# A change to a kernel

A Trainium2 kernel in Tile for eight cores. Each change is traced through the code before it is run; then its result is given, and at the end why.

## The inputs

From the reference program:

~~~python
D_MODEL = 2048
BATCH = 1
SEQ = 512
DEPTH = 1
N_META = 16
EPS = 1e-6
MLA_HEADS = 16
Q_LORA = 512
KV_LORA = 512
QK_NOPE = 128
QK_ROPE = 64
V_HEAD = 128
ROPE_THETA = 10000.0
Q_BLOCK = 128
SSM_WIDTH = 1024
SSM_GROUP = 16
SSM_GROUPS = SSM_WIDTH // SSM_GROUP
SSM_STATE = 64
DT_MIN = 1e-3
DT_MAX = 1e-1
N_BRANCH = 2
D_FF = -(-8 * D_MODEL // (3 * 256)) * 256
OFF_Q = Q_LORA
OFF_KV = OFF_Q + KV_LORA
OFF_KR = OFF_KV + QK_ROPE
OFF_U = OFF_KR + SSM_WIDTH
IN_WIDTH = OFF_U + N_BRANCH * D_MODEL
kernel_name = "hybrid_mla_s5_gated_block"
~~~

## The kernel

This version passes the check below. Parts that the changes do not touch are left out, as marked.

~~~python
import math
import numpy as np
import concourse.bass as bass
from concourse import mybir
AF = mybir.ActivationFunctionType
ALU = mybir.AluOpType
AX = mybir.AxisListType
BF = mybir.dt.bfloat16
HF = mybir.dt.float16
F32 = mybir.dt.float32
ALL = ("core_a", "core_b", "hbm")
GROUPS = [list(range(8))]
D = 2048
T = 528
NT = 512
NM = 16
EPS = 1e-6
OFF_KR = 1024
OFF_U = 1088
OFF_G = 2112
FF = 704
NC = 132
INV2PI = 0.15915494309189535
TWOPI = 6.283185
MAGIC = 12582912.0
NEG = -1.0e30
# ... lines 27 to 48 left out
class Arena:
    def __init__(self, pool, limit):
        self.pool, self.limit, self.used = pool, limit, []
    def __call__(self, name, shape, dtype, life):
# ... lines 53 to 63 left out
        return self.pool.tile(shape, dtype, name=name, tag=name, offset=off)
def _host_tables():
    half = 32
    freqs = (10000.0 ** (-np.arange(half, dtype=np.float32) / half)).astype(np.float32)
    ang = np.arange(T, dtype=np.float32)[:, None] * freqs[None, :]
    c, s = np.cos(ang).T, np.sin(ang).T
    cos = np.concatenate([c, c, c, c], 0)
    sin = np.concatenate([-s, s, -s, s], 0)
    return np.concatenate([cos, sin], 1).astype(np.float16)
ORDERED = {mybir.EngineType.PE, mybir.EngineType.DVE, mybir.EngineType.Activation, mybir.EngineType.Pool}
def kernel(tc, ins, outs):
    with tc.manual_schedule(engines=ORDERED):
        _body(tc, ins, outs)
def _body(tc, ins, outs):
    nc = tc.nc
    out = outs[0]
    V, S, G, PE = nc.vector, nc.scalar, nc.gpsimd, nc.tensor
    pid = nc.partition_id()
    streams = [0]
    def gather(dst, src, pattern="R p f -> S p R f"):
        streams[0] += 1
        with tc.collective(replica_groups=GROUPS, shared_outs=[dst], sems=1, stream=f"s{streams[0] % 4}") as cc:
            (recv,) = cc.sems
            inc = cc.remote_dma_broadcast_einops(dst, src, remote_sem=recv, repeat=pattern)
            cc.wait_inc(recv, inc, acquire=[dst])
    def after(dma, inst):
        tc.add_manual_dep(dma.ins, inst.ins.name,
                          mybir.DependencyInfo(mybir.DependencyClass.Sync, mybir.DependencyReason.DATA), reason="order of loads")
    with tc.sbuf_pool(name="sb", bufs=1) as pool, tc.psum_pool(name="pp", bufs=1) as pp:
        al = Arena(pool, 207 * 1024)
        def P1(name="ps", dtype=F32, w=512):
            return pp.tile([128, w], dtype, tag="ps", bufs=4, name=name)
        def P2(name="ps2"):
            return pp.tile([128, 1024], F32, tag="ps2", bufs=2, name=name)
        gm = al("gm", [128, 128], BF, (0, 0))
        V.memset(gm[:], 0.0)
        ident = al("ident", [128, 128], BF, (0, 99))
        identf = al("identf", [128, 128], F32, (0, 1))
# ... lines 102 to 110 left out
        ones = al("ones", [128, 128], BF, (0, 99))
        V.memset(ones[:], 1.0)
        cst = al("cst", [128, 4], F32, (0, 99))
        for i, v in enumerate([EPS, -0.5 * math.log(192.0), 0.25 * TWOPI]):
            V.memset(cst[:, i:i + 1], v)
        c_eps, c_sc, c_q = cst[:, 0:1], cst[:, 1:2], cst[:, 2:3]
        w_in = ins["w_in"]
        xq = [al(f"xq{q}", [128, 4, 512], BF, (0, 0)) for q in range(4)]
        wqkv = [al(f"wqkv{q}", [128, 4, 128], BF, (0, 0)) for q in range(4)]
        def load_x(q):
            nc.sync.dma_start(out=xq[q][:], in_=ins["x"][0, :, 512 * q:512 * q + 512].rearrange("(i p) c -> p i c", p=128))
        def load_w(q):
            nc.sync.dma_start(out=wqkv[q][:], in_=w_in[0, 512 * q:512 * q + 512, bass.ds(pid * 128, 128)].rearrange("(k p) c -> p k c", p=128))
        for f, q in ((load_x, 0), (load_x, 1), (load_w, 0), (load_x, 2), (load_w, 1), (load_x, 3), (load_w, 2), (load_w, 3)):
            f(q)
        ms = al("ms", [128, 256], BF, (0, 0))
        nc.scalar.dma_start(out=ms[:], in_=ins["meta_tokens"][:, :].rearrange("t (s c) -> (t s) c", s=8))
        nc.scalar.dma_start(out=gm[0:16, :], in_=ins["norm_mix"][0, :].rearrange("(k p) -> k p", p=128))
        nc.scalar.dma_start(out=xm[0:NM, :], in_=ins["meta_tokens"][:, :])
        S.preload_act_table_set("natural_log_exp_and_others")
        wu = al("wu", [128, 16, 128], BF, (0, 2))
        for z in range(2):
            nc.sync.dma_start(out=wu[:, 8 * z:8 * z + 8], in_=w_in[0, 1024 * z:1024 * z + 1024, bass.ds(pid * 128 + OFF_U, 128)].rearrange("(k p) c -> p k c", p=128))
        gscr = nc.dram_tensor("gscr", [1024], BF)
        G.dma_start(out=gscr[0:512], in_=ins["norm_q"][0, :])
        G.dma_start(out=gscr[512:1024], in_=ins["norm_kv"][0, :])
        glat = al("glat", [128, 1], BF, (0, 1))
        G.dma_start(out=glat[:], in_=gscr[bass.ds(pid * 128, 128)].rearrange("(p o) -> p o", o=1))
        wkr = al("wkr", [128, 16, 64], BF, (0, 2))
        nc.sync.dma_start(out=wkr[:], in_=w_in[0, :, OFF_KR:OFF_U].rearrange("(k p) c -> p k c", p=128))
        L4 = (0, 4)
        lre = al("lre", [128, 4], BF, L4)
        lim = al("lim", [128, 4], BF, L4)
        lst = al("lst", [128, 4], BF, L4)
        for g2 in range(2):
            rows = slice(64 * g2, 64 * g2 + 64)
# ... lines 147 to 166 left out
        nc.sync.dma_start(out=rope[:], in_=ropetab[:].rearrange("p (a t) -> p a t", a=2)[:, :, NM:T])
        ropek = al("ropek", [128, 2, 66], HF, (0, 3))
        for a in range(2):
            nc.sync.dma_start(out=ropek[:, a, :], in_=ropetab[:, bass.ds(pid * 66 + a * T, 66)])
        selm = al("selm", [128, 16], F32, (0, 1))
        V.memset(selm[:], 1.0)
        G.affine_select(out=selm[:], in_=selm[:], compare_op=ALU.is_ge, fill=0.0, base=0, pattern=[[-8, 16]], channel_multiplier=1)
        G.affine_select(out=selm[:], in_=selm[:], compare_op=ALU.is_ge, fill=0.0, base=7, pattern=[[8, 16]], channel_multiplier=-1)
        tri = al("tri", [128, 128], BF, (0, 4))
        V.memset(tri[:], 0.0)
        G.affine_select(out=tri[:], in_=tri[:], compare_op=ALU.is_ge, fill=NEG, base=0,
                        pattern=[[-1, 128]], channel_multiplier=1)
        sel = al("sel", [8, 2], BF, (0, 3))
        V.memset(sel[:], 1.0)
        G.affine_select(out=sel[:, 0:1], in_=sel[:, 0:1], compare_op=ALU.is_gt, fill=0.0, base=4, pattern=[[0, 1]], channel_multiplier=-1)
        G.affine_select(out=sel[:, 1:2], in_=sel[:, 1:2], compare_op=ALU.is_ge, fill=0.0, base=-4, pattern=[[0, 1]], channel_multiplier=1)
        selb = al("selb", [8, 2, 128], BF, (0, 3))
        G.tensor_copy(selb[:], sel[:].unsqueeze(2).to_broadcast([8, 2, 128]))
        Wr = al("Wr", [128, 4, 7, 32], BF, L4)
        Wi = al("Wi", [128, 4, 7, 32], BF, L4)
        ctr = al("ctr", [128, 4, 32], BF, L4)
        cti = al("cti", [128, 4, 32], BF, L4)
        for t in (Wr, Wi, ctr, cti):
            G.memset(t[:], 0.0)
        qr = al("qr", [128, 2, NT], HF, (0, 4))
        G.memset(qr[:], 0.0)
        vv = al("vv", [128, 5, 256], BF, (0, 4))
        G.memset(vv[:, 4, :], 0.0)
        rv = al("rv", [128, 5], F32, (0, 3))
        G.memset(rv[:], 1.0)
        Pt_ = {}
        for t in range(8):
            i = t % 4
            Pt_[t] = al(f"P{t}", [128, (i + 2) * 128], BF, (0, 4))
            G.memset(Pt_[t][:, 144 + 128 * i:(i + 2) * 128], 0.0)
        pw = al("pw", [128, 8], F32, L4)
        for i, v in enumerate((1, 2, 3, 4, 3, 2, 1)):
            G.memset(pw[:, i:i + 1], float(v))
        cio = al("cio", [128, NC + 4], F32, L4)
        ioi = al("ioi", [128, NC], mybir.dt.int32, L4)
        G.iota(ioi[:], pattern=[[1, NC]], base=1, channel_multiplier=0)
        G.tensor_copy(cio[:, 0:NC], ioi[:])
        wps = P1("wps")
        for _ in range(6):
            PE.matmul(wps[:], lhsT=warm[:, 0:128], rhs=warm[:], start=True, stop=True)
        gps_ = P1("gmps", BF, 1024)
        PE.transpose(gps_[:, 0:128], gm[:], ident[:])
        gmf = al("gmf", [128, 16], F32, (0, 4))
        V.tensor_copy(gmf[:], gps_[:, 0:16])
        gmb = al("gmb", [128, 16], BF, (0, 2))
        V.tensor_copy(gmb[:], gps_[:, 0:16])
        xT = al("xT", [128, 16, T], BF, (0, 2))
        hT = al("hT", [128, 16, T], BF, (1, 4))
        ss = al("ss", [128, 4, 4], F32, (0, 1))
        ssm = al("ssm", [128, 1], F32, (0, 1))
        junk = al("junk", [128, 512], BF, (0, 1))
        junk2 = al("junk2", [128, 512], BF, (0, 1))
        lat_ps = P2("latps")
        wqg = []
        def lat_mm(k):
            for c in range(2):
                PE.matmul(lat_ps[:, 512 * c:512 * c + 264], lhsT=wqg[k // 4][:, k % 4, :], rhs=xT[:, k, 264 * c:264 * c + 264],
                          start=(k == 0), stop=(k == 15))
        def square(q, i):
            S.activation(junk[:], xq[q][:, i, :], AF.Square, accum_out=ss[:, i, q:q + 1])
        sst = al("sst", [128, 4], F32, (1, 1))
        for k in range(16):
            q, kk = divmod(k, 4)
            tp = P1("tp", BF, 1024)
            for i in range(4):
                PE.transpose(tp[:, 128 * i:128 * i + 128], xq[q][:, i, 128 * kk:128 * kk + 128], ident[:])
            if kk == 0:
                for i in range(3):
# ... lines 240 to 243 left out
            if k == 1:
                tm_ = P1("tpm", BF, 1024)
                for m in range(16):
                    PE.transpose(tm_[:, NM * m:NM * m + NM], xm[:, 128 * m:128 * m + 128], ident[:, 0:NM])
                V.tensor_copy(xT[:, :, 0:NM], tm_[:, 0:256].rearrange("p (k t) -> p k t", k=16))
            if kk == 0:
                t = al(f"wqg{q}", [128, 4, 128], HF, (0, 0))
                (V if q == 3 else G).tensor_tensor(t[:], wqkv[q][:], gmb[:, 4 * q:4 * q + 4].unsqueeze(2).to_broadcast([128, 4, 128]), ALU.mult)
                wqg.append(t)
            if kk == 1:
                V.scalar_tensor_tensor(junk2[:], xq[q][:, 3, :], 1.0, xq[q][:, 3, :], ALU.mult, ALU.mult, accum_out=ss[:, 3, q:q + 1])
            if k == 14:
                V.tensor_reduce(sst[:], ss[:], AX.X, ALU.add)
            if k >= 3:
                lat_mm(k - 3)
        ebm, eb = P1("ebm"), P1("eb")
        PE.matmul(ebm[:, 0:NM], lhsT=ssm[:, 0:1].to_broadcast([128, 128]), rhs=selm[:], start=True, stop=True)
        lat_mm(13)
        for i in range(4):
            PE.matmul(eb[:, 128 * i:128 * i + 128], lhsT=sst[:, i:i + 1].to_broadcast([128, 128]), rhs=identf[:], start=True, stop=True)
        lat_mm(14)
        lat_mm(15)
        def two(ap):
            return ap.rearrange("p (c n) -> p c n", c=2)
        wug = al("wug", [128, 16, 128], HF, (1, 2))
        for z in range(2):
            kz = slice(8 * z, 8 * z + 8)
            V.tensor_tensor(wug[:, kz], wu[:, kz], gmb[:, kz].unsqueeze(2).to_broadcast([128, 8, 128]), ALU.mult)
        u_ps = P2("ups")
        def u_mm(k):
            for c in range(2):
                PE.matmul(u_ps[:, 512 * c:512 * c + 264], lhsT=wug[:, k, :], rhs=xT[:, k, 264 * c:264 * c + 264],
                          start=(k == 0), stop=(k == 15))
        for k in range(8):
            u_mm(k)
        def tiny(name, w=4):
            return al(name, [128, w], F32, L4)
        lr, li, st = tiny("lr"), tiny("li"), tiny("st")
        lrs, ph, kk_, tau, tau4 = tiny("lrs"), tiny("ph"), tiny("kk"), tiny("tau"), tiny("tau4")
        tm, lm, mg = tiny("tm", 28), tiny("lm", 28), tiny("mg", 28)
        cs, rn = tiny("cs", 56), tiny("rn", 56)
        rn4 = tiny("rn4")
        rb = al("rb", [128, T], F32, (1, 4))
        lnt = al("lnt", [128, T], F32, (1, 3))
        S.activation(lnt[:, 0:NM], ebm[:, 0:NM], AF.Ln, bias=c_eps, scale=1.0 / D)
        S.activation(lnt[:, NM:T], eb[:], AF.Ln, bias=c_eps, scale=1.0 / D)
        S.activation(rb[:], lnt[:], AF.Exp, scale=-0.5)
        rb2 = al("rb2", [1, T], F32, (1, 1))
        latsq = al("latsq", [128, T], BF, (1, 1))
        latv = two(lat_ps[:])[:, :, 0:264]
        S.activation(two(latsq[:]), latv, AF.Square)
        S.activation(rb2[:], lnt[0:1, :], AF.Exp, scale=-1.0)
        S.activation(st[:], lst[:], AF.Exp)
        glatf = al("glatf", [128, 1], F32, (0, 1))
        V.tensor_copy(glatf[:], glat[:])
        mylat = al("mylat", [128, T], HF, (1, 1))
        mylat_i = V.scalar_tensor_tensor(two(mylat[:]), latv, glatf[:, 0:1], two(rb[:]), ALU.mult, ALU.mult)
        wkg = al("wkg", [128, 16, 128], HF, (1, 2))
        G.tensor_tensor(wkg[:, :, 0:64], wkr[:], gmb[:].unsqueeze(2).to_broadcast([128, 16, 64]), ALU.mult)
        G.tensor_copy(wkg[:, :, 64:96], wkg[:, :, 32:64])
        G.tensor_copy(wkg[:, :, 96:128], wkg[:, :, 0:32])
        lat = al("lat", [128, 8, T], HF, (1, 3))
        gather(lat[:], mylat[:])
        wqs = al("wqs", [128, 4, 128], BF, (0, 3))
        wqp = al("wqp", [128, 4, 128], BF, (0, 3))
        src5 = wq[:].rearrange("p k (h c) -> p k h c", h=2)
        dst5 = wqs[:].rearrange("p k (h c) -> p k h c", h=2)
        for k in range(4):
            G.tensor_copy(wqp[:, k, :].rearrange("p (h c) -> p h c", h=2), src5[:, k, :, 128:192])
            G.tensor_copy(dst5[:, k, :, 0:32], src5[:, k, :, 160:192])
            G.tensor_copy(dst5[:, k, :, 32:64], src5[:, k, :, 128:160])
        mypart = al("mypart", [1, 2, T], BF, (1, 1))
        mpf = al("mpf", [1, T], F32, (1, 1))
        for c in range(2):
            sq_ps = P1("sqps")
            PE.matmul(sq_ps[:, 0:264], lhsT=ones[:], rhs=latsq[:, 264 * c:264 * c + 264], start=True, stop=True)
            V.tensor_tensor(mpf[:, 264 * c:264 * c + 264], sq_ps[0:1, 0:264], rb2[:, 264 * c:264 * c + 264], ALU.mult)
        V.tensor_copy(mypart[:, 0, :], mpf[:])
        V.tensor_tensor(mypart[:, 1, :], mpf[:], mypart[:, 0, :], ALU.subtract)
        part = al("part", [8, 2, T], BF, (1, 3))
        gather(part[:].rearrange("r a t -> r (a t)"), mypart[:].rearrange("o a t -> o (a t)"), "R p f -> S (R p) f")
        for k in range(8, 16):
            u_mm(k)
        for k in range(8):
            S.activation(hT[:, k, :], xT[:, k, :], AF.Copy, scale=gmf[:, k:k + 1])
        wkv = al("wkv", [128, 4, 512], BF, (1, 3))
        d = nc.sync.dma_start(out=wkv[:], in_=ins["w_kv_up"][0].rearrange("(k p) c -> p k c", p=128))
        after(d, mylat_i)
        kr_ps = P1("krps")
# ... lines 333 to 336 left out
        U = al("U", [128, 4, NC], BF, (2, 4))
# ... lines 338 to 341 left out
        V.tensor_tensor(kb[:], kr_ps[64:128, 0:66], ropek[64:128, 1, :], ALU.mult)
        V.tensor_tensor(ka[:], ka[:], kb[:], ALU.add)
        kmine_i = V.tensor_tensor(kmine[:], ka[:], rb[0:64, bass.ds(pid * 66, 66)], ALU.mult)
        krope = al("krope", [128, 8, 66], HF, (2, 4))
        gather(krope[0:64], kmine[:])
        wg = al("wg", [128, 2, 16, 256], BF, (1, 4))
        for b in range(2):
            d = nc.sync.dma_start(out=wg[:, b], in_=w_in[0, :, bass.ds(pid * 256 + OFF_G + b * D, 256)].rearrange("(k p) c -> p k c", p=128))
            after(d, kmine_i)
        wgu = [al(f"wgu{c}", [128, 4, 2 * FF], BF, ((4, 5, 5, 5)[c], 7)) for c in range(4)]
        def load_ffn(c, dep):
            t = wgu[c]
            rows = slice(512 * c, 512 * c + 512)
            g_, u_ = ins["w_ffn_gate"][0, rows, :], ins["w_ffn_up"][0, rows, :]
            for o, src in ((t[:, :, 0:FF], g_), (t[:, :, FF:FF + 64], u_[:, 640:704]), (t[:, :, FF + 64:2 * FF], u_[:, 0:640])):
                d = nc.sync.dma_start(out=o, in_=src.rearrange("(k p) c -> p k c", p=128))
                after(d, dep)
        krf = krope[:].rearrange("p r t -> p (r t)")
        for k in range(8, 12):
            G.tensor_scalar(hT[:, k, :], xT[:, k, :], gmf[:, k:k + 1], None, ALU.mult)
        def v4(ap, b):
            return ap.rearrange("p (j m) -> p j m", j=4)
        def bc(ap, m):
            return ap.unsqueeze(2).to_broadcast([128, 4, m])
        V.tensor_copy(lr[:], lre[:])
        V.tensor_copy(li[:], lim[:])
# ... lines 368 to 370 left out
        V.tensor_tensor(v4(lm[:], 7), bc(lrs[:], 7), m7, ALU.mult)
        S.activation(mg[:], lm[:], AF.Exp)
        V.tensor_scalar(kk_[:], ph[:], INV2PI, MAGIC, ALU.mult, ALU.add)
        V.tensor_scalar(kk_[:], kk_[:], MAGIC, None, ALU.subtract)
        for c in (6.28125, 1.9340515136718750e-03, 1.2556659146887157e-06):
            V.scalar_tensor_tensor(ph[:], kk_[:], -c, ph[:], ALU.mult, ALU.add)
        V.tensor_scalar(tau[:], ph[:], INV2PI, None, ALU.mult)
        V.tensor_scalar(tau4[:], tau[:], 4.0, None, ALU.mult)
        V.tensor_scalar(rn4[:], tau4[:], MAGIC, None, ALU.add)
        V.tensor_scalar(rn4[:], rn4[:], MAGIC, None, ALU.subtract)
        V.tensor_tensor(tau4[:], tau4[:], rn4[:], ALU.subtract)
        V.tensor_tensor(v4(tm[:], 7), bc(tau[:], 7), m7, ALU.mult)
        V.tensor_scalar(cs[:, 0:28], tm[:], 0.25, None, ALU.add)
        V.tensor_copy(cs[:, 28:56], tm[:])
        V.tensor_scalar(rn[:], cs[:], MAGIC, None, ALU.add)
        V.tensor_scalar(rn[:], rn[:], MAGIC, None, ALU.subtract)
        V.tensor_tensor(cs[:], cs[:], rn[:], ALU.subtract)
        for j in range(4):
            for t in range(4):
                (V, G)[t % 2].tensor_copy(U[32 * t:32 * t + 32, j, :], uT[32 * j:32 * j + 32, :].rearrange("p (c t) -> p c t", t=4)[:, :, t])
        EC = al("EC", [128, 4 * NC], BF, (1, 4))
        ES = al("ES", [128, 4 * NC], BF, (1, 4))
        tha = al("tha", [128, 4 * NC], F32, (1, 4))
        rnc = al("rnc", [128, 4 * NC], F32, (1, 4))
        rns = al("rns", [128, 4 * NC], F32, (1, 4))
        rho = al("rho", [128, 4, NC], F32, (1, 4))
        def s5_tables():
            V.tensor_tensor(v4(tha[:], NC), tau4[:].unsqueeze(2).to_broadcast([128, 4, NC]),
                            cio[:, 0:NC].unsqueeze(1).to_broadcast([128, 4, NC]), ALU.mult)
            for rr, a in ((rnc, 0.25), (rns, 0.0)):
                V.tensor_scalar(rr[:], tha[:], a, MAGIC, ALU.add, ALU.add)
                V.scalar_tensor_tensor(rr[:], rr[:], MAGIC, tha[:], ALU.subtract, ALU.subtract)
            V.tensor_copy(rho[:], v4(mg[:], 7)[:, :, 3:4].to_broadcast([128, 4, NC]))
            V.memset(rho[:, :, 0:1], 0.0)
        def s5_sin():
            S.activation(cs[:], cs[:], AF.Sin, scale=TWOPI)
            S.activation(EC[:], rnc[:], AF.Sin, scale=-TWOPI, bias=c_q)
            S.activation(ES[:], rns[:], AF.Sin, scale=-TWOPI)
            S.preload_act_table_set("natural_log_exp_and_others")
# ... lines 410 to 424 left out
        def s5_b0():
            G.tensor_tensor(den[:], lr[:], lr[:], ALU.mult)
            G.tensor_tensor(t1[:], li[:], li[:], ALU.mult)
            G.tensor_tensor(den[:], den[:], t1[:], ALU.add)
            V.reciprocal(den[:], den[:])
            G.tensor_copy(df[:], dbf[:])
# ... lines 431 to 483 left out
        def s5_wt():
            for i, w in enumerate((Wr, Wi)):
                tp = P1("wtp", BF, 1024)
                for j in range(4):
                    PE.transpose(tp[:, 128 * j:128 * j + 128], w[:, j, 0:4, :].rearrange("p i c -> p (i c)"), ident[:])
                S.activation(Wt[:, i].rearrange("p j c -> p (j c)"), tp[:, 0:512], AF.Copy)
# ... lines 490 to 498 left out
        LS = (3, 4)
# ... lines 500 to 504 left out
        def s5_inject():
            for i, dst in enumerate((wrb, wib)):
                ps = P2("wps2")
                for j in range(4):
                    o = 512 * (j // 2) + NC * (j % 2)
                    PE.matmul(ps[:, o:o + NC], lhsT=Wt[:, i, j, :], rhs=U[:, j, :], start=True, stop=True)
                S.activation(two(dst[:]), two(ps[:])[:, :, 0:264], AF.Copy)
        def scan_a():
            V.tensor_tensor(sa[:], wrb[:], EC[:], ALU.mult)
            V.tensor_tensor(sb[:], wib[:], ES[:], ALU.mult)
            V.tensor_tensor(sc[:], wib[:], EC[:], ALU.mult)
            V.tensor_tensor(sd[:], wrb[:], ES[:], ALU.mult)
            V.tensor_tensor(wr2[:], sa[:], sb[:], ALU.add)
            V.tensor_tensor(wi2[:], sc[:], sd[:], ALU.subtract)
        def scan_b(i):
            rf_ = rho[:].rearrange("p j c -> p (j c)")
            V.tensor_tensor_scan((wrb, wib)[i][:], rf_, (wr2, wi2)[i][:], 0.0, ALU.mult, ALU.add)
        def scan_c():
            V.tensor_tensor(sa[:], wrb[:], EC[:], ALU.mult)
            V.tensor_tensor(sb[:], wib[:], ES[:], ALU.mult)
            V.tensor_tensor(sc[:], wrb[:], ES[:], ALU.mult)
            V.tensor_tensor(sd[:], wib[:], EC[:], ALU.mult)
            V.tensor_tensor(Xr[:].rearrange("p j c -> p (j c)"), sa[:], sb[:], ALU.subtract)
            V.tensor_tensor(Xi[:].rearrange("p j c -> p (j c)"), sc[:], sd[:], ALU.add)
# ... lines 529 to 531 left out
        def s5_y():
            y_ps = P1("yps")
            for j in range(4):
                o = y_ps[:, 128 * j:128 * j + 128]
                PE.matmul(o, lhsT=Mt[:, j, :], rhs=U[:, j, 4:NC], start=True, stop=False)
                PE.matmul(o, lhsT=Vr[:, j].rearrange("p t c -> p (t c)"), rhs=Xr[:, j, 3:NC - 1], start=False, stop=False)
                PE.matmul(o, lhsT=Vi[:, j].rearrange("p t c -> p (t c)"), rhs=Xi[:, j, 3:NC - 1], start=False, stop=True)
            return y_ps
        def s5_out(y_ps):
            S.activation(gy[:], y_ps[:], AF.Gelu_apprx_tanh)
            for j in range(4):
                for t in range(4):
                    E = (G, V, S, V)[t]
# ... lines 545 to 550 left out
        def gate(n):
            bj, part_ = divmod(n, 2)
            b, j = divmod(bj, 2)
            if part_ == 0:
                gate_ps[bj] = P1("gps")
            ps = gate_ps[bj]
            for k in range(8 * part_, 8 * part_ + 8):
                PE.matmul(ps[:], lhsT=wg[:, b, k, 128 * j:128 * j + 128], rhs=hT[:, k, NM:T], start=(k == 0), stop=(k == 15))
        def gate_out(bj):
            V.tensor_tensor(zg[:, bj, :], gate_ps[bj][:], rb[:, NM:T], ALU.mult)
        rq = al("rq", [128, NT], HF, (3, 3))
        rqf = al("rqf", [128, NT], F32, (3, 3))
        rkv = al("rkv", [128, T], F32, (3, 3))
        lnk = al("lnk", [128, T], F32, (3, 3))
        cq = al("cq", [128, NT], HF, (3, 3))
        sq = al("sq", [128, NT], HF, (3, 3))
        qn = al("qn", [128, 2, NT], HF, (3, 4))
        kn = al("kn", [128, 2, T], HF, (3, 4))
        VT = [(128 * i, min(128 * i + 128, T)) for i in range(5)]
        def up_q(lhs):
            ps = P1("qps")
            for k in range(4):
                PE.matmul(ps[:], lhsT=lhs(k), rhs=lat[:, k, NM:T], start=(k == 0), stop=(k == 3))
            return ps
        def up_k(h):
            ps = P2("kps")
            for k in range(4):
                for c in range(2):
                    PE.matmul(ps[:, 512 * c:512 * c + 264], lhsT=wkv[:, k, 256 * h:256 * h + 128],
                              rhs=lat[:, 4 + k, 264 * c:264 * c + 264], start=(k == 0), stop=(k == 3))
            V.tensor_tensor(two(kn[:, h, :]), two(ps[:])[:, :, 0:264], two(rkv[:]), ALU.mult)
        wv = wkv[:].rearrange("p k (h c) -> p k h c", h=2)
        def up_v(i):
            a, b = VT[i]
            ps = P1("vps")
            for k in range(4):
                PE.matmul(ps[0:b - a, 0:256], lhsT=lat[:, 4 + k, a:b], rhs=wv[:, k, :, 128:256], start=(k == 0), stop=(k == 3))
            S.activation(vv[0:b - a, i, :], ps[0:b - a, 0:256], AF.Copy, scale=rv[0:b - a, i:i + 1])
        ps_q0 = up_q(lambda k: wq[:, k, 0:128])
        ps_q1 = up_q(lambda k: wq[:, k, 192:320])
        qs_ps = P1("qsps")
        for a in range(2):
            PE.matmul(qs_ps[:], lhsT=selb[:, 0, :], rhs=part[:, a, NM:T], start=(a == 0), stop=(a == 1))
        ks_ps = P2("ksps")
        for c in range(2):
            for a in range(2):
                PE.matmul(ks_ps[:, 512 * c:512 * c + 264], lhsT=selb[:, 1, :], rhs=part[:, a, 264 * c:264 * c + 264],
                          start=(a == 0), stop=(a == 1))
        vt_ps = P1("vtps")
        for i, (a, b) in enumerate(VT):
            for z in range(2):
                PE.matmul(vt_ps[0:b - a, i:i + 1], lhsT=part[:, z, a:b], rhs=sel[:, 1:2], start=(z == 0), stop=(z == 1))
        S.activation(rqf[:], qs_ps[:], AF.Ln, bias=c_eps, scale=1.0 / 512)
        S.activation(two(lnk[:]), two(ks_ps[:])[:, :, 0:264], AF.Ln, bias=c_eps, scale=1.0 / 512)
        S.activation(rq[:], rqf[:], AF.Exp, scale=-0.5, bias=c_sc)
        S.activation(rkv[:], lnk[:], AF.Exp, scale=-0.5)
        for sl, n in ((slice(0, 4), 128), (slice(4, 5), 16)):
            S.activation(rv[0:n, sl], vt_ps[0:n, sl], AF.Ln, bias=cst[0:n, 0:1], scale=1.0 / 512)
            S.activation(rv[0:n, sl], rv[0:n, sl], AF.Exp, scale=-0.5)
        for k in range(12, 16):
            V.tensor_scalar(hT[:, k, :], xT[:, k, :], gmf[:, k:k + 1], None, ALU.mult)
        s5_tables()
        s5_b0()
        V.tensor_copy(krope[64:128], krope[0:64])
        V.tensor_tensor(qn[:, 0, :], ps_q0[:], rq[:], ALU.mult)
        s5_sin()
        s5_b()
# ... lines 618 to 630 left out
        PT = [al(f"PT{h}", [128, 5, NT], BF, (3, 4)) for h in range(2)]
        Pts = {}
        def score(t):
            h, i = divmod(t, 4)
            W = 144 + 128 * i
            nb = i + 2
            sps = P2("sps")
            qsl = slice(128 * i, 128 * i + 128)
            for a, b in [(0, min(W, 512)), (512, W)]:
                if a >= b:
                    continue
                PE.matmul(sps[:, a:b], lhsT=qn[:, h, qsl], rhs=kn[:, h, a:b], start=True, stop=False)
                PE.matmul(sps[:, a:b], lhsT=qr[:, h, qsl], rhs=krf[:, a:b], start=False, stop=False)
                m0 = 16 + 128 * i
                x, y = max(a, m0), b
                PE.matmul(sps[:, x:y], lhsT=ident[:], rhs=tri[:, x - m0:y - m0], start=False, stop=True)
            Pt = Pt_[t]
            mx = al(f"mx{h}{i}", [128, 1], F32, (3, 4))
            V.tensor_reduce(mx[:], sps[:, 0:W], AX.X, ALU.max, negate=True)
            sm = al(f"sm{h}{i}", [128, 1], F32, (3, 4))
            S.activation(Pt[:, 0:W], sps[:, 0:W], AF.Exp, bias=mx[:, 0:1], accum_out=sm[:, 0:1])
            Pts[t] = (Pt, sm, W)
        def norm(t):
            Pt, sm, W = Pts[t]
            V.reciprocal(sm[:], sm[:])
            return V.tensor_scalar(Pt[:, 0:W], Pt[:, 0:W], sm[:, 0:1], None, ALU.mult)
        def trans(t, E="S"):
            h, i = divmod(t, 4)
            nb = i + 2
            tp = P1("ptp", BF, 1024)
            for b in range(nb):
                PE.transpose(tp[:, 128 * b:128 * b + 128], Pts[t][0][:, 128 * b:128 * b + 128], ident[:])
            dst = PT[h][:, 0:nb, 128 * i:128 * i + 128]
            src = tp[:, 0:nb * 128].rearrange("p (b q) -> p b q", b=nb)
            if E == "S":
                S.activation(dst, src, AF.Copy)
            else:
                V.tensor_copy(dst, src)
        def pv(h):
            ops = P1("ops")
            for b in range(5):
                q0 = 128 * max(b - 1, 0)
                PE.matmul(ops[:, q0:NT], lhsT=vv[:, b, 128 * h:128 * h + 128], rhs=PT[h][:, b, q0:NT], start=(b == 0), stop=(b == 4))
            mine = al(f"attnm{h}", [128, NT], BF, (3, 4))
            r = S.activation(mine[:], ops[:], AF.Copy)
            gather(attn[h][:], mine[:])
            return r
        wproj = al("wproj", [128, 16, 256], BF, (1, 5))
        d = nc.sync.dma_start(out=wproj[:], in_=ins["w_attn_proj"][0].rearrange("(k p) c -> p k c", p=128))
        after(d, kmine_i)
        wglu = al("wglu", [128, 2, 8, 256], BF, (1, 5))
        for b, n in enumerate(("w_glu_val", "w_glu_gate")):
            d = nc.sync.dma_start(out=wglu[:, b], in_=ins[n][0].rearrange("(k p) c -> p k c", p=128))
            after(d, kmine_i)
        wout = al("wout", [128, 16, 256], BF, (1, 6))
        d = nc.sync.dma_start(out=wout[:], in_=ins["w_out"][0].rearrange("(k p) c -> p k c", p=128))
        after(d, kmine_i)
        xo = al("xo", [128, 4, 256], BF, (1, 6))
        d = nc.sync.dma_start(out=xo[:], in_=ins["x"][0, :, bass.ds(pid * 256, 256)].rearrange("(i p) c -> p i c", p=128))
        after(d, kmine_i)
        gffn = al("gffn", [128, 2], BF, (1, 6))
        nc.sync.dma_start(out=gffn[:], in_=ins["norm_ffn"][0, :].rearrange("(k p) -> p k", p=128))
        gfin = al("gfin", [128, 256], BF, (1, 9))
        nc.sync.dma_start(out=gfin[:], in_=ins["norm_final"][:].unsqueeze(0).to_broadcast([128, 256]))
        score(0)
        up_k(1)
# ... lines 697 to 709 left out
        trans(2)
        n3 = norm(3)
        load_ffn(0, n3)
        gate_out(0)
        score(4)
        gate(2)
        trans(3)
# ... lines 717 to 738 left out
        trans(7)
        scan_b(1)
        scan_c()
        load_ffn(1, pv(1))
        gate(6)
        y_ps = s5_y()
        gate(7)
        gate_out(3)
        s5_out(y_ps)
        tz = al("tz", [128, 4, NT], BF, (5, 5))
        tz_i = S.activation(tz[:], zg[:], AF.Tanh, scale=0.5)
        load_ffn(2, tz_i)
# ... lines 751 to 753 left out
        HT = NT // 2
        def ht(s):
            return slice(HT * s, HT * s + HT)
        def jj(ap):
            return ap.rearrange("p (j t) -> p j t", j=2)
        mix = [al(f"mix{s}", [128, 8, 2, HT], BF, (5, 6)) for s in range(2)]
        def proj(s):
            ps = P1("aps")
            for j in range(2):
                for k in range(16):
                    h, r = divmod(k, 8)
                    PE.matmul(ps[:, HT * j:HT * j + HT], lhsT=wproj[:, 2 * r + h, 128 * j:128 * j + 128],
                              rhs=attn[h][:, r, ht(s)], start=(k == 0), stop=(k == 15))
            return ps
# ... lines 768 to 824 left out
        def rstd2(s):
            rps = P1("rps")
            for a in range(2):
                PE.matmul(rps[:, 0:HT], lhsT=ones[0:8, :], rhs=part2[s][:, HT * a:HT * a + HT], start=(a == 0), stop=(a == 1))
            S.activation(rff[s][:], rps[:, 0:HT], AF.Ln, bias=c_eps, scale=1.0 / D)
            S.activation(rff[s][:], rff[s][:], AF.Exp, scale=-0.5)
# ... lines 831 to 839 left out
        def ffmm(ps, c, s, width=128):
            for r in range(8):
                for j in range(2):
                    k = 2 * r + j
                    PE.matmul(ps, lhsT=wgu[k // 4][:, k % 4, c:c + 128], rhs=h2ag[s][:, r, j, :], start=(k == 0), stop=(k == 15))
# ... lines 845 to 852 left out
        SLOT = {0: ("a", 0), 1: ("a", 1), 2: ("b", 0), 3: ("b", 1), 4: ("c", 0)}
# ... lines 854 to 883 left out
        def merge5(s):
            t, m = ffag[(5, s)]
            for two_ in range(2):
                G.tensor_copy(m[64 * two_:64 * two_ + 64], t[:].rearrange("p (r two) t -> p two r t", two=2)[:, two_])
# ... lines 888 to 961 left out
~~~

## The check

Each version is built for the chip and then run in the instruction-level simulator with its race detector on. The run must end, and the outputs must be finite and agree with the reference within bounds. A version can fail by a data race, a semaphore race, a deadlock, NaN or inf, wrong values, a read of memory that it has not written, or a refusal by the build. The simulator fills memory that was never written with NaN and refuses most reads of bytes that still belong to an earlier tile. Tile gives a tile its slot at its first write; tiles of one tag take their slots in the order in which the code first writes them, while other ready work may be reordered; a deadlock over slots is found when the kernel is built.

## Change 1, to the kernel above

~~~diff
--- before.py
+++ after.py
@@ -126,16 +126,13 @@
         ms = al("ms", [128, 256], BF, (0, 0))
         nc.scalar.dma_start(out=ms[:], in_=ins["meta_tokens"][:, :].rearrange("t (s c) -> (t s) c", s=8))
         nc.scalar.dma_start(out=gm[0:16, :], in_=ins["norm_mix"][0, :].rearrange("(k p) -> k p", p=128))
+        nc.scalar.dma_start(out=gm[16:20, :], in_=ins["norm_q"][0, :].rearrange("(k p) -> k p", p=128))
+        nc.scalar.dma_start(out=gm[20:24, :], in_=ins["norm_kv"][0, :].rearrange("(k p) -> k p", p=128))
         nc.scalar.dma_start(out=xm[0:NM, :], in_=ins["meta_tokens"][:, :])
         S.preload_act_table_set("natural_log_exp_and_others")
         wu = al("wu", [128, 16, 128], BF, (0, 2))
         for z in range(2):
             nc.sync.dma_start(out=wu[:, 8 * z:8 * z + 8], in_=w_in[0, 1024 * z:1024 * z + 1024, bass.ds(pid * 128 + OFF_U, 128)].rearrange("(k p) c -> p k c", p=128))
-        gscr = nc.dram_tensor("gscr", [1024], BF)
-        G.dma_start(out=gscr[0:512], in_=ins["norm_q"][0, :])
-        G.dma_start(out=gscr[512:1024], in_=ins["norm_kv"][0, :])
-        glat = al("glat", [128, 1], BF, (0, 1))
-        G.dma_start(out=glat[:], in_=gscr[bass.ds(pid * 128, 128)].rearrange("(p o) -> p o", o=1))
         wkr = al("wkr", [128, 16, 64], BF, (0, 2))
         nc.sync.dma_start(out=wkr[:], in_=w_in[0, :, OFF_KR:OFF_U].rearrange("(k p) c -> p k c", p=128))
         L4 = (0, 4)
@@ -172,49 +169,17 @@
         V.memset(selm[:], 1.0)
         G.affine_select(out=selm[:], in_=selm[:], compare_op=ALU.is_ge, fill=0.0, base=0, pattern=[[-8, 16]], channel_multiplier=1)
         G.affine_select(out=selm[:], in_=selm[:], compare_op=ALU.is_ge, fill=0.0, base=7, pattern=[[8, 16]], channel_multiplier=-1)
-        tri = al("tri", [128, 128], BF, (0, 4))
-        V.memset(tri[:], 0.0)
-        G.affine_select(out=tri[:], in_=tri[:], compare_op=ALU.is_ge, fill=NEG, base=0,
-                        pattern=[[-1, 128]], channel_multiplier=1)
-        sel = al("sel", [8, 2], BF, (0, 3))
-        V.memset(sel[:], 1.0)
-        G.affine_select(out=sel[:, 0:1], in_=sel[:, 0:1], compare_op=ALU.is_gt, fill=0.0, base=4, pattern=[[0, 1]], channel_multiplier=-1)
-        G.affine_select(out=sel[:, 1:2], in_=sel[:, 1:2], compare_op=ALU.is_ge, fill=0.0, base=-4, pattern=[[0, 1]], channel_multiplier=1)
-        selb = al("selb", [8, 2, 128], BF, (0, 3))
-        G.tensor_copy(selb[:], sel[:].unsqueeze(2).to_broadcast([8, 2, 128]))
-        Wr = al("Wr", [128, 4, 7, 32], BF, L4)
-        Wi = al("Wi", [128, 4, 7, 32], BF, L4)
-        ctr = al("ctr", [128, 4, 32], BF, L4)
-        cti = al("cti", [128, 4, 32], BF, L4)
-        for t in (Wr, Wi, ctr, cti):
-            G.memset(t[:], 0.0)
-        qr = al("qr", [128, 2, NT], HF, (0, 4))
-        G.memset(qr[:], 0.0)
-        vv = al("vv", [128, 5, 256], BF, (0, 4))
-        G.memset(vv[:, 4, :], 0.0)
-        rv = al("rv", [128, 5], F32, (0, 3))
-        G.memset(rv[:], 1.0)
-        Pt_ = {}
-        for t in range(8):
-            i = t % 4
-            Pt_[t] = al(f"P{t}", [128, (i + 2) * 128], BF, (0, 4))
-            G.memset(Pt_[t][:, 144 + 128 * i:(i + 2) * 128], 0.0)
-        pw = al("pw", [128, 8], F32, L4)
-        for i, v in enumerate((1, 2, 3, 4, 3, 2, 1)):
-            G.memset(pw[:, i:i + 1], float(v))
-        cio = al("cio", [128, NC + 4], F32, L4)
-        ioi = al("ioi", [128, NC], mybir.dt.int32, L4)
-        G.iota(ioi[:], pattern=[[1, NC]], base=1, channel_multiplier=0)
-        G.tensor_copy(cio[:, 0:NC], ioi[:])
         wps = P1("wps")
         for _ in range(6):
             PE.matmul(wps[:], lhsT=warm[:, 0:128], rhs=warm[:], start=True, stop=True)
         gps_ = P1("gmps", BF, 1024)
         PE.transpose(gps_[:, 0:128], gm[:], ident[:])
-        gmf = al("gmf", [128, 16], F32, (0, 4))
-        V.tensor_copy(gmf[:], gps_[:, 0:16])
+        gmf = al("gmf", [128, 24], F32, (0, 4))
+        V.tensor_copy(gmf[:], gps_[:, 0:24])
         gmb = al("gmb", [128, 16], BF, (0, 2))
         V.tensor_copy(gmb[:], gps_[:, 0:16])
+        glatf = al("glatf", [128, 1], F32, (0, 1))
+        V.tensor_copy(glatf[:], gmf[:, bass.ds(pid + 16, 1)])
         xT = al("xT", [128, 16, T], BF, (0, 2))
         hT = al("hT", [128, 16, T], BF, (1, 4))
         ss = al("ss", [128, 4, 4], F32, (0, 1))
@@ -229,7 +194,11 @@
                           start=(k == 0), stop=(k == 15))
         def square(q, i):
             S.activation(junk[:], xq[q][:, i, :], AF.Square, accum_out=ss[:, i, q:q + 1])
-        sst = al("sst", [128, 4], F32, (1, 1))
+        mylat = al("mylat", [128, T + 10], HF, (0, 1))
+        identh = al("identh", [128, 128], HF, (0, 3))
+        V.tensor_copy(identh[:], ident[:])
+        sst = al("sst", [128, 5], F32, (0, 1))
+        V.memset(sst[:], 1.0)
         for k in range(16):
             q, kk = divmod(k, 4)
             tp = P1("tp", BF, 1024)
@@ -252,19 +221,50 @@
                 wqg.append(t)
             if kk == 1:
                 V.scalar_tensor_tensor(junk2[:], xq[q][:, 3, :], 1.0, xq[q][:, 3, :], ALU.mult, ALU.mult, accum_out=ss[:, 3, q:q + 1])
+            if k == 12:
+                psm = P1("psm")
+                PE.matmul(psm[0:16, 0:1], lhsT=selm[:], rhs=ssm[:, 0:1], start=True, stop=True)
+                V.tensor_copy(sst[0:16, 0:1], psm[0:16, 0:1])
             if k == 14:
-                V.tensor_reduce(sst[:], ss[:], AX.X, ALU.add)
+                V.tensor_reduce(sst[:, 1:5], ss[:], AX.X, ALU.add)
+                lnt = al("lnt", [128, 5], F32, (0, 1))
+                rbt = al("rbt", [128, 5], F32, (0, 1))
+                rb2t = al("rb2t", [128, 5], F32, (0, 3))
+                S.activation(lnt[:], sst[:], AF.Ln, bias=c_eps, scale=1.0 / D)
+                S.activation(rbt[:], lnt[:], AF.Exp, scale=-0.5)
+                S.activation(rb2t[:], lnt[:], AF.Exp, scale=-1.0)
             if k >= 3:
                 lat_mm(k - 3)
+        lat_mm(13)
         ebm, eb = P1("ebm"), P1("eb")
-        PE.matmul(ebm[:, 0:NM], lhsT=ssm[:, 0:1].to_broadcast([128, 128]), rhs=selm[:], start=True, stop=True)
-        lat_mm(13)
+        PE.matmul(ebm[:, 0:NM], lhsT=rbt[:, 0:1].to_broadcast([128, 128]), rhs=identf[:, 0:NM], start=True, stop=True)
         for i in range(4):
-            PE.matmul(eb[:, 128 * i:128 * i + 128], lhsT=sst[:, i:i + 1].to_broadcast([128, 128]), rhs=identf[:], start=True, stop=True)
+            PE.matmul(eb[:, 128 * i:128 * i + 128], lhsT=rbt[:, i + 1:i + 2].to_broadcast([128, 128]), rhs=identf[:], start=True, stop=True)
         lat_mm(14)
         lat_mm(15)
         def two(ap):
             return ap.rearrange("p (c n) -> p c n", c=2)
+        tri = al("tri", [128, 128], BF, (0, 4))
+        V.memset(tri[:], 0.0)
+        G.affine_select(out=tri[:], in_=tri[:], compare_op=ALU.is_ge, fill=NEG, base=0,
+                        pattern=[[-1, 128]], channel_multiplier=1)
+        Wr = al("Wr", [128, 4, 7, 32], BF, L4)
+        Wi = al("Wi", [128, 4, 7, 32], BF, L4)
+        ctr = al("ctr", [128, 4, 32], BF, L4)
+        cti = al("cti", [128, 4, 32], BF, L4)
+        for t in (Wr, Wi, ctr, cti):
+            G.memset(t[:], 0.0)
+        qr = al("qr", [128, 2, NT], HF, (0, 4))
+        G.memset(qr[:], 0.0)
+        vv = al("vv", [128, 5, 256], BF, (0, 4))
+        G.memset(vv[:, 0, :], 0.0)
+        pw = al("pw", [128, 8], F32, L4)
+        for i, v in enumerate((1, 2, 3, 4, 3, 2, 1)):
+            G.memset(pw[:, i:i + 1], float(v))
+        cio = al("cio", [128, NC + 4], F32, L4)
+        ioi = al("ioi", [128, NC], mybir.dt.int32, L4)
+        G.iota(ioi[:], pattern=[[1, NC]], base=1, channel_multiplier=0)
+        G.tensor_copy(cio[:, 0:NC], ioi[:])
         wug = al("wug", [128, 16, 128], HF, (1, 2))
         for z in range(2):
             kz = slice(8 * z, 8 * z + 8)
@@ -284,26 +284,28 @@
         cs, rn = tiny("cs", 56), tiny("rn", 56)
         rn4 = tiny("rn4")
         rb = al("rb", [128, T], F32, (1, 4))
-        lnt = al("lnt", [128, T], F32, (1, 3))
-        S.activation(lnt[:, 0:NM], ebm[:, 0:NM], AF.Ln, bias=c_eps, scale=1.0 / D)
-        S.activation(lnt[:, NM:T], eb[:], AF.Ln, bias=c_eps, scale=1.0 / D)
-        S.activation(rb[:], lnt[:], AF.Exp, scale=-0.5)
-        rb2 = al("rb2", [1, T], F32, (1, 1))
         latsq = al("latsq", [128, T], BF, (1, 1))
         latv = two(lat_ps[:])[:, :, 0:264]
         S.activation(two(latsq[:]), latv, AF.Square)
-        S.activation(rb2[:], lnt[0:1, :], AF.Exp, scale=-1.0)
-        S.activation(st[:], lst[:], AF.Exp)
-        glatf = al("glatf", [128, 1], F32, (0, 1))
-        V.tensor_copy(glatf[:], glat[:])
-        mylat = al("mylat", [128, T], HF, (1, 1))
-        mylat_i = V.scalar_tensor_tensor(two(mylat[:]), latv, glatf[:, 0:1], two(rb[:]), ALU.mult, ALU.mult)
+        V.scalar_tensor_tensor(mylat[:, 0:NM], lat_ps[:, 0:NM], glatf[:, 0:1], ebm[:, 0:NM], ALU.mult, ALU.mult)
+        V.scalar_tensor_tensor(mylat[:, NM:264], lat_ps[:, NM:264], glatf[:, 0:1], eb[:, 0:248], ALU.mult, ALU.mult)
+        mylat_i = V.scalar_tensor_tensor(mylat[:, 264:T], lat_ps[:, 512:776], glatf[:, 0:1], eb[:, 248:512], ALU.mult, ALU.mult)
+        CH = [(0, 128)] + [(NM + 128 * i, NM + 128 * i + 128) for i in range(4)]
+        st_ps = P1("stps")
+        for c, (a, b) in enumerate(CH):
+            PE.matmul(st_ps[:, c:c + 1], lhsT=latsq[:, a:b], rhs=ones[:, 0:1], start=True, stop=True)
+        mst = mylat[:, T:T + 10].bitcast(BF).rearrange("p (c z) -> p c z", z=2)
+        V.tensor_copy(mst[:, :, 0], st_ps[:, 0:5])
+        V.tensor_tensor(mst[:, :, 1], st_ps[:, 0:5], mst[:, :, 0], ALU.subtract)
         wkg = al("wkg", [128, 16, 128], HF, (1, 2))
         G.tensor_tensor(wkg[:, :, 0:64], wkr[:], gmb[:].unsqueeze(2).to_broadcast([128, 16, 64]), ALU.mult)
         G.tensor_copy(wkg[:, :, 64:96], wkg[:, :, 32:64])
         G.tensor_copy(wkg[:, :, 96:128], wkg[:, :, 0:32])
-        lat = al("lat", [128, 8, T], HF, (1, 3))
+        lat = al("lat", [128, 8, T + 10], HF, (1, 3))
         gather(lat[:], mylat[:])
+        S.activation(rb[:, 0:NM], ebm[:, 0:NM], AF.Copy)
+        S.activation(rb[:, NM:T], eb[:], AF.Copy)
+        S.activation(st[:], lst[:], AF.Exp)
         wqs = al("wqs", [128, 4, 128], BF, (0, 3))
         wqp = al("wqp", [128, 4, 128], BF, (0, 3))
         src5 = wq[:].rearrange("p k (h c) -> p k h c", h=2)
@@ -312,16 +314,6 @@
             G.tensor_copy(wqp[:, k, :].rearrange("p (h c) -> p h c", h=2), src5[:, k, :, 128:192])
             G.tensor_copy(dst5[:, k, :, 0:32], src5[:, k, :, 160:192])
             G.tensor_copy(dst5[:, k, :, 32:64], src5[:, k, :, 128:160])
-        mypart = al("mypart", [1, 2, T], BF, (1, 1))
-        mpf = al("mpf", [1, T], F32, (1, 1))
-        for c in range(2):
-            sq_ps = P1("sqps")
-            PE.matmul(sq_ps[:, 0:264], lhsT=ones[:], rhs=latsq[:, 264 * c:264 * c + 264], start=True, stop=True)
-            V.tensor_tensor(mpf[:, 264 * c:264 * c + 264], sq_ps[0:1, 0:264], rb2[:, 264 * c:264 * c + 264], ALU.mult)
-        V.tensor_copy(mypart[:, 0, :], mpf[:])
-        V.tensor_tensor(mypart[:, 1, :], mpf[:], mypart[:, 0, :], ALU.subtract)
-        part = al("part", [8, 2, T], BF, (1, 3))
-        gather(part[:].rearrange("r a t -> r (a t)"), mypart[:].rearrange("o a t -> o (a t)"), "R p f -> S (R p) f")
         for k in range(8, 16):
             u_mm(k)
         for k in range(8):
@@ -344,11 +336,7 @@
         kmine_i = V.tensor_tensor(kmine[:], ka[:], rb[0:64, bass.ds(pid * 66, 66)], ALU.mult)
         krope = al("krope", [128, 8, 66], HF, (2, 4))
         gather(krope[0:64], kmine[:])
-        wg = al("wg", [128, 2, 16, 256], BF, (1, 4))
-        for b in range(2):
-            d = nc.sync.dma_start(out=wg[:, b], in_=w_in[0, :, bass.ds(pid * 256 + OFF_G + b * D, 256)].rearrange("(k p) c -> p k c", p=128))
-            after(d, kmine_i)
-        wgu = [al(f"wgu{c}", [128, 4, 2 * FF], BF, ((4, 5, 5, 5)[c], 7)) for c in range(4)]
+        wgu = [al(f"wgu{c}", [128, 4, 2 * FF], BF, ((4, 4, 5, 5)[c], 7)) for c in range(4)]
         def load_ffn(c, dep):
             t = wgu[c]
             rows = slice(512 * c, 512 * c + 512)
@@ -357,8 +345,6 @@
                 d = nc.sync.dma_start(out=o, in_=src.rearrange("(k p) c -> p k c", p=128))
                 after(d, dep)
         krf = krope[:].rearrange("p r t -> p (r t)")
-        for k in range(8, 12):
-            G.tensor_scalar(hT[:, k, :], xT[:, k, :], gmf[:, k:k + 1], None, ALU.mult)
         def v4(ap, b):
             return ap.rearrange("p (j m) -> p j m", j=4)
         def bc(ap, m):
@@ -374,7 +360,11 @@
         V.tensor_scalar(kk_[:], kk_[:], MAGIC, None, ALU.subtract)
         for c in (6.28125, 1.9340515136718750e-03, 1.2556659146887157e-06):
             V.scalar_tensor_tensor(ph[:], kk_[:], -c, ph[:], ALU.mult, ALU.add)
-        V.tensor_scalar(tau[:], ph[:], INV2PI, None, ALU.mult)
+        tau_i = V.tensor_scalar(tau[:], ph[:], INV2PI, None, ALU.mult)
+        wg = al("wg", [128, 2, 16, 256], BF, (1, 4))
+        for b in range(2):
+            d = nc.sync.dma_start(out=wg[:, b], in_=w_in[0, :, bass.ds(pid * 256 + OFF_G + b * D, 256)].rearrange("(k p) c -> p k c", p=128))
+            after(d, tau_i)
         V.tensor_scalar(tau4[:], tau[:], 4.0, None, ALU.mult)
         V.tensor_scalar(rn4[:], tau4[:], MAGIC, None, ALU.add)
         V.tensor_scalar(rn4[:], rn4[:], MAGIC, None, ALU.subtract)
@@ -385,6 +375,8 @@
         V.tensor_scalar(rn[:], cs[:], MAGIC, None, ALU.add)
         V.tensor_scalar(rn[:], rn[:], MAGIC, None, ALU.subtract)
         V.tensor_tensor(cs[:], cs[:], rn[:], ALU.subtract)
+        for k in range(8, 12):
+            V.tensor_scalar(hT[:, k, :], xT[:, k, :], gmf[:, k:k + 1], None, ALU.mult)
         for j in range(4):
             for t in range(4):
                 (V, G)[t % 2].tensor_copy(U[32 * t:32 * t + 32, j, :], uT[32 * j:32 * j + 32, :].rearrange("p (c t) -> p c t", t=4)[:, :, t])
@@ -559,14 +551,16 @@
         def gate_out(bj):
             V.tensor_tensor(zg[:, bj, :], gate_ps[bj][:], rb[:, NM:T], ALU.mult)
         rq = al("rq", [128, NT], HF, (3, 3))
-        rqf = al("rqf", [128, NT], F32, (3, 3))
-        rkv = al("rkv", [128, T], F32, (3, 3))
-        lnk = al("lnk", [128, T], F32, (3, 3))
+        rkv = al("rkv", [128, T], HF, (3, 3))
+        rqt = al("rqt", [128, 5], HF, (3, 3))
+        rkt = al("rkt", [128, 5], HF, (3, 3))
+        rv = al("rv", [128, 5], F32, (3, 3))
+        SS = al("SS", [128, 2, 5], F32, (3, 3))
         cq = al("cq", [128, NT], HF, (3, 3))
         sq = al("sq", [128, NT], HF, (3, 3))
         qn = al("qn", [128, 2, NT], HF, (3, 4))
         kn = al("kn", [128, 2, T], HF, (3, 4))
-        VT = [(128 * i, min(128 * i + 128, T)) for i in range(5)]
+        VT = CH
         def up_q(lhs):
             ps = P1("qps")
             for k in range(4):
@@ -582,31 +576,31 @@
         wv = wkv[:].rearrange("p k (h c) -> p k h c", h=2)
         def up_v(i):
             a, b = VT[i]
+            n = NM if i == 0 else 128
             ps = P1("vps")
             for k in range(4):
-                PE.matmul(ps[0:b - a, 0:256], lhsT=lat[:, 4 + k, a:b], rhs=wv[:, k, :, 128:256], start=(k == 0), stop=(k == 3))
-            S.activation(vv[0:b - a, i, :], ps[0:b - a, 0:256], AF.Copy, scale=rv[0:b - a, i:i + 1])
+                PE.matmul(ps[:, 0:256], lhsT=lat[:, 4 + k, a:b], rhs=wv[:, k, :, 128:256], start=(k == 0), stop=(k == 3))
+            S.activation(vv[0:n, i, :], ps[0:n, 0:256], AF.Copy, scale=rv[0:n, i:i + 1])
         ps_q0 = up_q(lambda k: wq[:, k, 0:128])
         ps_q1 = up_q(lambda k: wq[:, k, 192:320])
+        latst = lat[:, :, T:T + 10].bitcast(BF)
+        for g in range(2):
+            V.tensor_reduce(SS[:, g, :], latst[:, 4 * g:4 * g + 4].rearrange("p r (c z) -> p c r z", z=2), AX.XY, ALU.add)
+        V.tensor_tensor(SS[:], SS[:], rb2t[:].unsqueeze(1).to_broadcast([128, 2, 5]), ALU.mult)
+        S.activation(SS[:], SS[:], AF.Ln, bias=c_eps, scale=1.0 / 512)
+        S.activation(rqt[:], SS[:, 0, :], AF.Exp, scale=-0.5, bias=c_sc)
+        S.activation(rkt[:], SS[:, 1, :], AF.Exp, scale=-0.5)
+        S.activation(rv[:], SS[:, 1, :], AF.Exp, scale=-0.5)
         qs_ps = P1("qsps")
-        for a in range(2):
-            PE.matmul(qs_ps[:], lhsT=selb[:, 0, :], rhs=part[:, a, NM:T], start=(a == 0), stop=(a == 1))
+        for i in range(4):
+            PE.matmul(qs_ps[:, 128 * i:128 * i + 128], lhsT=rqt[:, i + 1:i + 2].to_broadcast([128, 128]), rhs=identh[:], start=True, stop=True)
         ks_ps = P2("ksps")
-        for c in range(2):
-            for a in range(2):
-                PE.matmul(ks_ps[:, 512 * c:512 * c + 264], lhsT=selb[:, 1, :], rhs=part[:, a, 264 * c:264 * c + 264],
-                          start=(a == 0), stop=(a == 1))
-        vt_ps = P1("vtps")
-        for i, (a, b) in enumerate(VT):
-            for z in range(2):
-                PE.matmul(vt_ps[0:b - a, i:i + 1], lhsT=part[:, z, a:b], rhs=sel[:, 1:2], start=(z == 0), stop=(z == 1))
-        S.activation(rqf[:], qs_ps[:], AF.Ln, bias=c_eps, scale=1.0 / 512)
-        S.activation(two(lnk[:]), two(ks_ps[:])[:, :, 0:264], AF.Ln, bias=c_eps, scale=1.0 / 512)
-        S.activation(rq[:], rqf[:], AF.Exp, scale=-0.5, bias=c_sc)
-        S.activation(rkv[:], lnk[:], AF.Exp, scale=-0.5)
-        for sl, n in ((slice(0, 4), 128), (slice(4, 5), 16)):
-            S.activation(rv[0:n, sl], vt_ps[0:n, sl], AF.Ln, bias=cst[0:n, 0:1], scale=1.0 / 512)
-            S.activation(rv[0:n, sl], rv[0:n, sl], AF.Exp, scale=-0.5)
+        for i in range(4):
+            PE.matmul(ks_ps[:, 128 * i:128 * i + 128], lhsT=rkt[:, i + 1:i + 2].to_broadcast([128, 128]), rhs=identh[:], start=True, stop=True)
+        PE.matmul(ks_ps[:, 512:512 + NM], lhsT=rkt[:, 0:1].to_broadcast([128, 128]), rhs=identh[:, 0:NM], start=True, stop=True)
+        S.activation(rq[:], qs_ps[:], AF.Copy)
+        S.activation(rkv[:, NM:T], ks_ps[:, 0:512], AF.Copy)
+        S.activation(rkv[:, 0:NM], ks_ps[:, 512:512 + NM], AF.Copy)
         for k in range(12, 16):
             V.tensor_scalar(hT[:, k, :], xT[:, k, :], gmf[:, k:k + 1], None, ALU.mult)
         s5_tables()
@@ -644,7 +638,7 @@
                 m0 = 16 + 128 * i
                 x, y = max(a, m0), b
                 PE.matmul(sps[:, x:y], lhsT=ident[:], rhs=tri[:, x - m0:y - m0], start=False, stop=True)
-            Pt = Pt_[t]
+            Pt = al(f"P{t}", [128, W], BF, (3, 4))
             mx = al(f"mx{h}{i}", [128, 1], F32, (3, 4))
             V.tensor_reduce(mx[:], sps[:, 0:W], AX.X, ALU.max, negate=True)
             sm = al(f"sm{h}{i}", [128, 1], F32, (3, 4))
@@ -659,7 +653,8 @@
             nb = i + 2
             tp = P1("ptp", BF, 1024)
             for b in range(nb):
-                PE.transpose(tp[:, 128 * b:128 * b + 128], Pts[t][0][:, 128 * b:128 * b + 128], ident[:])
+                a, z = CH[b]
+                PE.transpose(tp[:, 128 * b:128 * b + 128], Pts[t][0][:, a:z], ident[:])
             dst = PT[h][:, 0:nb, 128 * i:128 * i + 128]
             src = tp[:, 0:nb * 128].rearrange("p (b q) -> p b q", b=nb)
             if E == "S":
@@ -677,17 +672,17 @@
             return r
         wproj = al("wproj", [128, 16, 256], BF, (1, 5))
         d = nc.sync.dma_start(out=wproj[:], in_=ins["w_attn_proj"][0].rearrange("(k p) c -> p k c", p=128))
-        after(d, kmine_i)
+        after(d, tau_i)
         wglu = al("wglu", [128, 2, 8, 256], BF, (1, 5))
         for b, n in enumerate(("w_glu_val", "w_glu_gate")):
             d = nc.sync.dma_start(out=wglu[:, b], in_=ins[n][0].rearrange("(k p) c -> p k c", p=128))
-            after(d, kmine_i)
+            after(d, tau_i)
         wout = al("wout", [128, 16, 256], BF, (1, 6))
         d = nc.sync.dma_start(out=wout[:], in_=ins["w_out"][0].rearrange("(k p) c -> p k c", p=128))
-        after(d, kmine_i)
+        after(d, tau_i)
         xo = al("xo", [128, 4, 256], BF, (1, 6))
         d = nc.sync.dma_start(out=xo[:], in_=ins["x"][0, :, bass.ds(pid * 256, 256)].rearrange("(i p) c -> p i c", p=128))
-        after(d, kmine_i)
+        after(d, tau_i)
         gffn = al("gffn", [128, 2], BF, (1, 6))
         nc.sync.dma_start(out=gffn[:], in_=ins["norm_ffn"][0, :].rearrange("(k p) -> p k", p=128))
         gfin = al("gfin", [128, 256], BF, (1, 9))
@@ -710,6 +705,7 @@
         trans(2)
         n3 = norm(3)
         load_ffn(0, n3)
+        load_ffn(1, n3)
         gate_out(0)
         score(4)
         gate(2)
@@ -739,7 +735,7 @@
         trans(7)
         scan_b(1)
         scan_c()
-        load_ffn(1, pv(1))
+        pv(1)
         gate(6)
         y_ps = s5_y()
         gate(7)
~~~

### Trace

1. The hunks, in order.
 - Loads: `gm[16:20]` and `gm[20:24]` take norm_q and norm_kv; `gscr` and `glat` go.
 - Setup: `sel`, `selb` and early `rv`, `Pt_` go; `tri`, `Wr`, `vv`, `pw`, `cio` move down; `gmf` grows to 24 columns; `glatf` comes from `gmf[:, bass.ds(pid + 16, 1)]`.
 - Tiles: `identh` is new; `mylat` grows to [128, 538] and `sst` to [128, 5].
 - k loop: `psm` on tag "ps"; `lnt`, `rbt`, `rb2t` [128, 5]. `ebm` and `eb` now broadcast `rbt`.
 - Latent: three `scalar_tensor_tensor` calls write `mylat`; `st_ps` on tag "ps" feeds `mst`; `lat` is [128, 8, 538]; `rb` is copied later; the `part` gather goes.
 - DMA: `wg` and others follow `tau_i`; `wgu1` lives (4, 7) and loads after `n3`.
 - hT: k = 8 to 11 moves to V.
 - Norms: `SS`, `rqt`, `rkt`, `rv`, then broadcasts into `qs_ps` and `ks_ps`.
 - Attention: `VT = CH`; `Pt` is allocated in `score` with width W; `trans` slices by `CH`.

2. Does `glatf` get the right gain? The gm memset precedes the DMAs. Rows 16 to 19 hold norm_q blocks 0 to 3; rows 20 to 23 hold norm_kv blocks. After the transpose, `gmf[:, 0:24]` holds them as columns. Core 0 reads column 16, core 3 column 19, core 4 column 20, core 7 column 23. This matches offset pid * 128 of the old 1024-entry scratch.

3. Is `ssm` ready at k = 12, and is `sst` fully written? The printed writer of `ssm` is absent: lines 240 to 243 are left out. They stand before the k == 12 block in the loop body. `V.memset(sst[:], 1.0)` fills all five columns, then `sst[0:16, 0:1]` takes `psm` and columns 1 to 4 take the reduce. With `selm[p, g]` equal to 1 for p // 8 == g, `psm[g]` is the sum over eight slices of meta token g. The unused rows are 1.0, so Ln stays finite.

4. Do `ebm` and `eb` hold the right rstd? The matmul sums rbt[p] * ident[p, n], which is rbt[n] on every output partition. `rbt` has one column per chunk, so `ebm[:, 0:16]` is meta tokens and `eb` tokens 16 to 527. Closed by `rhs=identf[:, 0:NM]` and `rhs=identf[:]`.

5. Can the "ps" ring block? After the loop `ebm`, `eb` and `stps` are live, three of four. `ebm` and `eb` end with the `S.activation(rb...)` copies, which read only those banks. Before that, `psm` ends at its V copy. Each release depends on earlier instructions, so the printed order shows no cycle.

6. The `mylat` writes need an operand check. The first is `V.scalar_tensor_tensor(mylat[:, 0:NM], lat_ps[:, 0:NM], glatf[:, 0:1], ebm[:, 0:NM], ...)`. `lat_ps = P2("latps")` and `ebm, eb = P1("ebm"), P1("eb")` both come from `tc.psum_pool`. Thus in0 and in1 are both PSUM tensors. The other two calls pair `lat_ps[:, NM:264]` with `eb[:, 0:248]`, and `lat_ps[:, 512:776]` with `eb[:, 248:512]`. Their widths are 248 and 264, and index 248 is token 264, so the mapping itself is right.

7. Is the pair allowed? The Trainium skill's PSUM page says that a VectorE instruction may take at most one tensor input from PSUM; given two, the chip reads the second as zeros without an error. It exempts pointer scalars, but `ebm` and `eb` are streamed tensors. The old line used `two(rb[:])`, an SBUF tile, as in1. The new copies into `rb` come after these instructions and feed none of them. Nothing closes this suspicion. All three calls break the operand rule on every core and schedule. If let through with the chip's behaviour, `mylat[:, 0:528]` would be zero and the attention branch wrong.

8. Are the ten extra columns of `mylat` written? `st_ps` gets columns 0 to 4, each a complete start/stop group, with 128 tokens as output partitions. `mst` is [128, 5, 2] in bf16 over 20 bytes; z = 0 takes the rounded value, z = 1 the remainder from one PSUM and one SBUF input. All bytes of the gather source have a writer.

9. Do the gathered statistics give the right norms? `latst[:, 4 * g:4 * g + 4]` becomes [128, 5, 4, 2], and AX.XY sums four cores and two parts into F32 `SS[:, g, :]`. Group 0 is q, group 1 kv. Multiplying by `rb2t` restores the squared rstd. Chunk 0's rows 16 to 127 have a false scale but stay finite. `rqt`, `rkt` and `rv` are written whole before their reads.

10. Can unwritten P columns reach a transpose? For t = 0, W = 144 and nb = 2: slices (0, 128) and (16, 144). For i = 1, the last is (144, 272) and W = 272. For i = 3, the last is (400, 528) and W = 528. Block 0 repeats keys 16 to 127, but `G.memset(vv[:, 0, :], 0.0)` followed by `vv[0:n, ...]` with n = 16 makes their values zero. In `pv`, block b starts at query 128 * max(b - 1, 0), which `trans` has written.

11. Space and load order: `wgu1` adds 4 * 1408 * 2 = 11264 bytes in phase 4, while the P tiles fall from 7168 to 5376 bytes. Parts of the Arena and other tiles are left out, so no total can be formed. `load_ffn(1, n3)` has its dependency through `after`, and the `tau_i` loads are created after `tau_i`. The left-out `s5_b`, `s5_c` and similar code cannot be judged for uses of removed names.

12. Weighing: the statistics, chunking and lifetimes hold on the printed lines. The two-PSUM operands of step 7 are certain and are met at instruction construction, before any value is compared. An operand the hardware rules do not allow is most likely refused by the build; wrong values rank second if it is accepted and zeros are modelled. A builder and simulator that allow the pair would leave a correct calculation, which is the main uncertainty. The forecast is a refusal.

Verdict before the run: the build refuses it (chance of passing: 36 in 100).

### Result

The version was refused by the build.

~~~text
AssertionError: scalar_tensor_tensor: in0 and in1 cannot both be in PSUM; an instruction reads at most one non-scalar input from PSUM (copy one to SBUF first)
~~~

## Trying a fix

Steps 6 and 7 found this fault: `in0` is `lat_ps`, `in1` is `ebm` or `eb`, both in PSUM. All three `mylat` calls need an SBUF second input. The existing fp32 copies into `rb` supply it, once placed first. No other printed call repeats the slip.

~~~diff
--- before.py
+++ after.py
@@ -285,10 +285,12 @@
         rn4 = tiny("rn4")
         rb = al("rb", [128, T], F32, (1, 4))
+        S.activation(rb[:, 0:NM], ebm[:, 0:NM], AF.Copy)
+        S.activation(rb[:, NM:T], eb[:], AF.Copy)
         latsq = al("latsq", [128, T], BF, (1, 1))
         latv = two(lat_ps[:])[:, :, 0:264]
         S.activation(two(latsq[:]), latv, AF.Square)
-        V.scalar_tensor_tensor(mylat[:, 0:NM], lat_ps[:, 0:NM], glatf[:, 0:1], ebm[:, 0:NM], ALU.mult, ALU.mult)
-        V.scalar_tensor_tensor(mylat[:, NM:264], lat_ps[:, NM:264], glatf[:, 0:1], eb[:, 0:248], ALU.mult, ALU.mult)
-        mylat_i = V.scalar_tensor_tensor(mylat[:, 264:T], lat_ps[:, 512:776], glatf[:, 0:1], eb[:, 248:512], ALU.mult, ALU.mult)
+        V.scalar_tensor_tensor(mylat[:, 0:NM], lat_ps[:, 0:NM], glatf[:, 0:1], rb[:, 0:NM], ALU.mult, ALU.mult)
+        V.scalar_tensor_tensor(mylat[:, NM:264], lat_ps[:, NM:264], glatf[:, 0:1], rb[:, NM:264], ALU.mult, ALU.mult)
+        mylat_i = V.scalar_tensor_tensor(mylat[:, 264:T], lat_ps[:, 512:776], glatf[:, 0:1], rb[:, 264:T], ALU.mult, ALU.mult)
         CH = [(0, 128)] + [(NM + 128 * i, NM + 128 * i + 128) for i in range(4)]
         st_ps = P1("stps")
@@ -304,6 +306,4 @@
         lat = al("lat", [128, 8, T + 10], HF, (1, 3))
         gather(lat[:], mylat[:])
-        S.activation(rb[:, 0:NM], ebm[:, 0:NM], AF.Copy)
-        S.activation(rb[:, NM:T], eb[:], AF.Copy)
         S.activation(st[:], lst[:], AF.Exp)
         wqs = al("wqs", [128, 4, 128], BF, (0, 3))
~~~

Each `mylat` call now has `lat_ps` as its only PSUM tensor, and `rb` holds the same fp32 values: columns 16 to 263 are `eb` 0 to 247, columns 264 to 527 the rest. The copies depend only on finished matmuls, so no cycle arises, and no tile or byte is added. The main risk is a second fault which the refusal hid, in left-out code, Arena space, or the new bitcasts and reductions. A pass is somewhat likelier than not. Chance of passing: 73 in 100.

The patched version passed the check.

The pass confirms that one PSUM stream per product satisfies the build and that no second fault shows in the simulator; the patched version was not run on a chip. The patch cures the fault and keeps the whole change except one overlap: the `mylat` products, and so the gather, now wait for the two copies into `rb`, which the change had placed behind the gather. An fp32 copy of the latent instead would need SBUF room of its own.

## Why change 1 failed

The deciding rule is in the message, and the Trainium skill's PSUM page gives VectorE the same limit. It concerns operand placement, so slots, order and values play no part. Before the change, `two(rb[:])` was in1: `rb` is an SBUF tile from `al`, and an Exp filled it before the product.

On a chip. The build refuses this version, so no program exists and nothing reaches a chip.

The trace in hindsight. The forecast was right. Step 6 found both PSUM operands and step 7 applied the limit; the message confirms it. Step 12's doubt, whether the builder would allow the pair, is settled: it refuses. The patched version keeps the chunked statistics, the `CH` slices, the `glatf` lookup and the `wgu1` lifetime. Its pass therefore supports steps 2 to 4 and 8 to 11 in the simulator. It tries step 5's ring only in another order, since the `rb` copies that end `ebm` and `eb` now stand before `st_ps`. Step 3 leaned on a writer of `ssm` in left-out lines, and step 11 left both the space total and uses of removed names in left-out code open; that pass answers these too.

To carry over. When a change makes a VectorE instruction with two tensor inputs read one of them straight from PSUM, trace each non-scalar input to its pool and count those in PSUM: at most one is allowed.
